# A change to a kernel

A Trainium2 kernel in raw Bass. Each change is traced through the code before it is run; then its result is given, and at the end why.

## The inputs

From the reference program:

~~~python
D_MODEL = 2048
BATCH = 1
SEQ = 256
DEPTH = 1
GRID_W = 64
D_MIX = D_MODEL
NH_A = 4
DH_A = D_MIX // 2 // NH_A
W_A = NH_A * DH_A
NH_B = 8
DH_B = (D_MIX - W_A) // NH_B
W_B = NH_B * DH_B
CHUNK = 64
WIN_ROWS_MAX = 8
WIN_COLS = 16
D_FF = ((8 * D_MODEL // 3 + 255) // 256) * 256
CONV_W = 3
N_MOD = 6
N_GATES = 4 * NH_A
IN_SIZES = (W_A, W_A, W_A, W_A, N_GATES, W_B, W_B, W_B)
IN_COLS = sum(IN_SIZES)
IN_SPLITS = tuple(int(s) for s in np.cumsum(IN_SIZES)[:-1])
EPS = 1e-6
DEPTH_2 = 2
N_MIXERS = 2
N_A = (DEPTH_2 + N_MIXERS - 1) // N_MIXERS
N_B = DEPTH_2 // N_MIXERS
NORM_EPS = 1e-6
SGU_BLOCK = 128
SGU_WIDTH = 2 * D_MODEL
SGU_GROUPS = 16
SGU_GROUP_DIM = SGU_WIDTH // SGU_GROUPS
MLA_HEADS = 16
Q_LORA_RANK = 448
KV_LORA_RANK = 512
QK_NOPE_DIM = 128
QK_ROPE_DIM = 64
V_HEAD_DIM = 128
MLA_WIDTH = MLA_HEADS * V_HEAD_DIM
ROPE_THETA = 10000.0
Q_BLOCK = 128
_drawn_inputs = setup_inputs
def setup_inputs(seed=0):
    out = dict(first_inputs(seed))
    for name, value in second_inputs(seed + 1).items():
        if name != "x":
            out[name + "_2"] = value
    return out
def setup_inputs(seed=0):
    import zlib
    import numpy as np
    out = dict(_drawn_inputs(seed))
    spreads = {}
    factors = {'g_norm1': 8.0,
     'g_head_a': 8.0,
     'rpb': 8.0,
     'g_norm2': 8.0,
     'conv_b': 8.0,
     'ada_b_2': 3.246,
     'post_g_2': 2.752,
     'sgu_norm_g_2': 6.012,
     'sgu_b_s_2': 5.077,
     'mla_q_norm_g_2': 8.0,
     'mla_kv_norm_g_2': 3.817}
    for name, (base, spread) in spreads.items():
        noise = np.random.default_rng([zlib.crc32(name.encode()), seed]).standard_normal(out[name].shape)
        drawn = base * np.exp(spread * noise) if base else spread * noise
        out[name] = __import__('jax').numpy.asarray(drawn.astype(out[name].dtype))
    for name, factor in factors.items():
        out[name] = (out[name] * factor).astype(out[name].dtype)
    return out
~~~

## The kernel

This version passes the check below. Parts that the changes do not touch are left out, as marked.

~~~python
from contextlib import ExitStack
import concourse.bass as bass
import numpy as np
from concourse import mybir
F32 = mybir.dt.float32
F32R = mybir.dt.float32r
ALU = mybir.AluOpType
ACT = mybir.ActivationFunctionType
AX = mybir.AxisListType
P = 128
D = 2048
KC = D // P
T = 256
# ... lines 14 to 24 left out
NH_B, DH_B = 8, 128
# ... lines 26 to 32 left out
MH, NOPE, ROPE, VD = 16, 128, 64, 128
# ... lines 34 to 47 left out
W_IN = ["ka", "qa", "va", "qb", "kb", "vb", "oa"]
# ... lines 49 to 66 left out
UNITS = 4
UCOLS = D // UNITS
APIECES = 8
APIECE = D // P // APIECES * UCOLS
FIRST_UNITS = 2 * UNITS
QUARTERS = 4
# ... lines 73 to 78 left out
ADA_SPANS = [("ka", 5, 11, 18), ("va", 0, 8, 15), ("qb", 0, 16, 28), ("vb", 0, 15, 19), ("w_out", 0, 13, 16),
             ("w_up0", 0, 40, 32), ("w_down0", 0, 32, 24), ("w_up1", 0, 44, 24), ("w_down1", 0, 26, 16), ("sgu_v", 3, 29, 40),
# ... lines 81 to 90 left out
BLOCK = 32
PCOL, _n = {}, 0
for _name, _cols in [("c", KC), ("c2", KC), ("bias", 12 * KC), ("g1", KC), ("ghead", 8), ("g2", KC),
                     ("conv", FC * 4), ("gfinal", KC), ("pre", 2 * KC), ("post", 2 * KC), ("gsgu", SC),
                     ("gq", 4), ("gkv", 4), ("bi", 1)]:
    PCOL[_name] = _n
    _n += _cols
NPAR = _n
# ... lines 99 to 105 stand in the diff
SPLIT_SOONER = [("w_up0", 0), ("lat", 0), ("sgu_v", 0), ("sgu_v", 1)]
H_NORMS = ["norm1", "norm2", "pre0", "pre1"]
A_STEPS = {("va", 7): ("scores", 0), ("qb", 1): ("mix", 0), ("qb", 3): ("norm", 0),
# ... lines 109 to 112 left out
B_WAVES = {("vb", 3): 0, ("vb", 4): 1, ("vb", 5): 2, ("vb", 7): 3, ("oa", 0): 4, ("oa", 1): 5, ("oa", 2): 6, ("oa", 3): 7,
           ("oa", 4): 8, ("oa", 5): 9}
# ... lines 115 to 122 left out
def build(nc, a):
    with ExitStack() as ctx:
# ... lines 125 to 151 left out
        ones = sb("ones", [P, P])
        rstd = sb("rstd", [P, T])
        o_ssq = cursor[0]
        ssq = sb("ssq", [P, 2, T])
        sqt = sb("sqt", [P, 2, T])
# ... lines 157 to 162 left out
        def work(name, shape, offset, dt=F32):
            return at_(name, shape, o_work + offset, dt)
# ... lines 165 to 177 left out
        ob = qb
        kb = work("kb", [P, 8, T], 9216)
        vb = work("vb", [P, TT, 1024], 11264)
        oa = work("oa", [P, 8, T], 0)
# ... lines 182 to 187 stand in the diff
        diag_a = at_("diag_a", [P, TT, P], o_nt)
        hf = at_("hf", [P, TT, DH_A], o_nt + 2 * T)
        bcol = at_("bcol", [P, 2, TT, GROW], o_ssq + 160)
        small_a = at_("small_a", [P, 4, 4], o_ssq + 304)
        wmask = at_("wmask", [P, GRID_W], o_ssq + 80)
        hb = sqt
# ... lines 194 to 197 left out
        ssqg = work("ssqg", [P, 2, T], 12288)
        sqtg = work("sqtg", [P, 2, T], 12800)
# ... lines 200 to 207 left out
        pre_bufs = [nt[:, 0:2, :], nt[:, 2:4, :], ssq[:, :, :], sqt[:, :, :]]
# ... lines 209 to 224 left out
        hd = [work(f"hd{j}", [P, 1408], o) for j, o in enumerate((0, 6144, 13568, 14976))]
# ... lines 226 to 229 left out
        v_lat = [at_(f"v_lat{g}", [P, TT, WCOLS], o) for g, o in enumerate((o_h + 4096, o_h + 5120, o_h + 6144, o_ssq))]
        pt = [work(f"pt{j}", [P, 384], o) for j, o in enumerate((1408, 7552))] + \
             [at_(f"pt{j}", [P, 384], o_nt + 384 * (j - 2)) for j in (2, 3)]
        pm = [ctx.enter_context(nc.psum_tensor(f"pm{b}", [P, 512], F32)) for b in range(2)]
        px = [ctx.enter_context(nc.psum_tensor(f"px{b}", [P, 512], F32)) for b in range(4)]
# ... lines 235 to 238 left out
        pn = px[0]
# ... lines 240 to 262 left out
        sq_ready = sem("sq_ready")
        sq_added = sem("sq_added")
# ... lines 265 to 267 left out
        ss_ready = sem("ss_ready")
        ms_ready = sem("ms_ready")
# ... lines 270 to 298 left out
        a_gated = sem("a_gated")
        mix_ready = sem("mix_ready")
# ... lines 301 to 306 left out
        b_num = sem("b_num")
        b_out = sem("b_out")
        mix_hi = sem("mix_hi")
# ... lines 310 to 319 left out
        sqg_ready = sem("sqg_ready")
        sqg_added = sem("sqg_added")
# ... lines 322 to 368 left out
        def pcol(name, c, rows=slice(0, P)):
            c = c + PCOL[name]
            return par[rows, c:c + 1] if isinstance(c, int) else par[rows, bass.ds(c, 1)]
# ... lines 372 to 380 left out
        def whole(ap):
            return ap.bitcast(F32)
        def both(ap):
            return lambda c: (ap[:, c, :], ap[:, c, 0:T])
# ... lines 385 to 411 left out
        def _(sp):
            sp.dma_start(par[:, :], a["par"]).then_inc(const_in, 16)
            sp.dma_start(flat(x[:, :, :]), a["x"]).then_inc(x_in, 16)
            def load_piece(q):
# ... lines 416 to 418 left out
                src = a["w_in"][q] if stage in W_IN else a[stage][j]
                sp.dma_start(raw[:, q % SLOTS, 0:elems(q)], src).then_inc(slot_full[q % SLOTS], 16)
# ... lines 421 to 437 left out
            sp.wait_ge(out_done, PAIRS * 16)
        @block.tensor
        def _(pe):
            def fold_group(n):
# ... lines 442 to 449 left out
                src = fold[:, s:s + count * UNITS, :].rearrange("p u (c j) -> p (u c) j", j=P // BLOCK)
# ... lines 451 to 454 left out
            def columns(stage, c, src, need=None, late=None, order=None):
# ... lines 456 to 459 left out
                for part in range(parts):
# ... lines 461 to 466 left out
                    for n_, k in enumerate(order or range(count)):
# ... lines 468 to 470 left out
                        last = part == parts - 1 and n_ == count - 1
# ... lines 472 to 490 left out
            def tokens(stage, blk, need=None, after=None, src=h):
                n, parts = UBASE[stage] + TT * blk, PARTS.get(stage, 4)
                for part in range(parts):
# ... lines 494 to 496 left out
                    for tt in range(TT):
# ... lines 498 to 500 left out
                        for k in range(4):
# ... lines 502 to 504 left out
                            h_hi, h_lo = src[:, kc, tt * P:(tt + 1) * P], src[:, kc, T + tt * P:T + (tt + 1) * P]
                            pe.matmul(dst[:, :], h_hi, wh[:, k, :], start=(kc == 0), stop=False, skip_group_check=True)
                            pe.matmul(dst[:, :], h_hi, wl[:, k, :], start=False, stop=False, skip_group_check=True)
                            mm = pe.matmul(dst[:, :], h_lo, wh[:, k, :], start=False, stop=(kc == 4 * parts - 1), skip_group_check=True)
# ... lines 509 to 522 left out
            def turn_row(q, meanwhile=None):
                if q:
                    pe.wait_ge(unit_taken, 2 * q)
                for v in (1, 0):
                    pe.wait_ge(row_copied, 2 * q + 2 - v)
                    for c in range(4):
                        j = 4 * v + c
                        pe.matmul(unit_bank[v][:, c:c + 1], row[0:1, j * P:(j + 1) * P], ones[0:1, 0:1], start=(c == 0), stop=False,
                                  skip_group_check=True)
# ... lines 532 to 534 left out
                for v in (1, 0):
                    for c in range(4):
                        j = 4 * v + c
# ... lines 538 to 560 stand in the diff
                if need is not None:
                    column_pair(stage, both(h), need)
                for c in range(2 if need is not None else 0, COLUMNS[stage][0]):
                    columns(stage, c, both(h))
            pe.wait_ge(ones_set, 1)
            for p in range(PAIRS):
                pe.wait_ge(x_sq, p + 1)
                for j in range(2):
                    mm = pe.matmul(pn[:, 0:T], ones[:, :], pre_bufs[p % 4][:, j, :], start=(p + j == 0), stop=(p + j == PAIRS))
                mm.then_inc(x_sq_taken if p < PAIRS - 1 else ss_ready, 1)
# ... lines 571 to 581 left out
            def column_part(c, q):
                pe.wait_ge(lo_ready, c + 1)
                wh, wl = halves(w_hi[:, c, :], KC), halves(w_lo[:, c, :], KC)
                for kc in range(4 * q, 4 * q + 4):
                    pe.wait_ge(h_ready, kc + 1)
                    hl, hi = both(h)(kc)
                    pe.matmul(ring[c][:, :], wh[:, kc, :], hl, start=(kc == 0), stop=False, skip_group_check=True)
                    mm = pe.matmul(ring[c][:, 0:T], wl[:, kc, :], hi, start=False, stop=(kc == KC - 1), skip_group_check=True)
# ... lines 590 to 639 left out
            def a_head_mix(hd_):
# ... lines 641 to 646 left out
                for tc in range(TT):
                    for d in range(2):
                        seen = range(tc + 1) if d == 0 else range(tc, TT)
                        for sc in seen:
                            first, last = sc == seen[0], sc == seen[-1]
                            probs = decay[:, d, sc * T + tc * P:sc * T + (tc + 1) * P]
                            pe.matmul(px[3][:, 2 * tc + d:2 * tc + d + 1], probs, ones[:, 0:1], start=first, stop=last)
                            mm = pe.matmul(px[1 + d][:, tc * DH_A:(tc + 1) * DH_A], probs, va[:, sc, hd_ * DH_A:(hd_ + 1) * DH_A],
                                           start=first, stop=last)
# ... lines 656 to 663 left out
            def b_wave(w):
                if 0 <= w - 1 < NH_B:
# ... lines 666 to 683 left out
                if w < NH_B:
# ... lines 685 to 688 left out
                    if w >= 4:
                        pe.wait_ge(b_out, w - 3)
                    for tt in range(TT):
                        mm = pe.matmul(px[w % 4][:, tt * T:(tt + 1) * T], qb[:, w, tt * P:(tt + 1) * P], kb[:, w, :],
# ... lines 693 to 699 stand in the diff
                    for sc in range(TT):
                        pe.transpose(px[1][:, sc * GROW:(sc + 1) * GROW], gates[0:GROW, 5, sc * P:(sc + 1) * P],
                                     ident[0:GROW, 0:GROW])
# ... lines 703 to 712 left out
            for part in W_IN:
# ... lines 714 to 716 left out
                else:
                    for c in range(8):
                        if part != "ka" or c >= len(FIRST_LOADS):
                            columns(part, c, both(h))
                        w_in_after(part, c)
            for c in range(KC):
# ... lines 723 to 729 stand in the diff
                if half == 0:
                    fold_group(2)
                for c in range(COLUMNS[down][0]):
# ... lines 733 to 740 stand in the diff
                s, r = g // 2 % 4, g % 2
                if g == 0:
                    pe.wait_ge(v_normed, 8)
# ... lines 744 to 754 left out
            for c in range(SC):
                columns("sgu_u", c, both(h))
# ... lines 757 to 761 left out
            for blk in range(TOKENS["sgu_out"]):
                tokens("sgu_out", blk, (lambda kc: pe.wait_ge(y_lo_ready, kc + 1)) if blk == 0 else None, src=y)
# ... lines 764 to 767 left out
            def pair_sum(p):
                buf = pre_bufs[p % 4]
                if p < PAIRS - 1:
                    pe.wait_ge(pre_added, p + 1)
                    pe.matmul(pn[:, 0:T], ones[:, :], buf[:, 0, :], start=(p == 0), stop=False).then_inc(pre_summed, 1)
                else:
                    pe.wait_ge(pre_sq, PAIRS)
                    for j in range(2):
                        mm = pe.matmul(pn[:, 0:T], ones[:, :], buf[:, j, :], start=False, stop=(j == 1))
                    mm.then_inc(ss_ready, 1)
# ... lines 778 to 783 left out
            pe.wait_ge(ms_ready, SUMS["finalg"])
# ... lines 785 to 802 left out
            def latent_squares():
# ... lines 804 to 806 left out
                mm.then_inc(ss_ready, 1)
# ... lines 808 to 810 left out
                mm.then_inc(ss_ready, 1)
# ... lines 812 to 836 left out
            pe.wait_ge(ms_ready, SUMS["q"])
            pe.wait_ge(fold_taken, 6)
            pe.wait_ge(kro_ready, 1)
            def project(hn, kcs):
                A, B, q = bank_a[hn % HBANKS], px[hn % HBANKS], piece("heads", hn)
                wh, wl = (halves(w[:, s, 0:4 * HEADW], 4) for w, s in ((w_hi, q % HSLOTS), (w_lo, q % SLOTS)))
                for kc in kcs:
# ... lines 844 to 850 left out
                    for dst, lo, c in ((A[:, 0:T], 0, 4 + kc), (A[:, T:2 * T], NOPE, 4 + kc), (B[:, 0:T], NOPE + 2 * ROPE, kc)):
                        cols = slice(lo, lo + P)
                        pe.matmul(dst, wh[:, kc, cols], lat_hl[:, c, 0:T], start=(kc == 0 and lo != NOPE), stop=False,
                                  skip_group_check=True)
# ... lines 855 to 874 left out
            def values(hn):
# ... lines 876 to 879 left out
                pe.matmul(A[:, P:T], v[:, 1, cols], pt[j][:, T:T + P], start=False, stop=True,
                          skip_group_check=True).then_inc(m_num, 1)
# ... lines 882 to 918 left out
            for p in range(PAIRS):
# ... lines 920 to 927 left out
        def _(act):
            chain = Chain(act, act_step)
            def split(q):
# ... lines 931 to 934 left out
                act.activation(w_hi[:, q % HSLOTS, 0:n], raw[:, q % SLOTS, 0:n], ACT.Copy).then_inc(hi_ready, 1)
# ... lines 936 to 938 left out
            def begin(stage, j=0, ahead=True):
                q = piece(stage, j)
                if ahead and q + AHEAD < TOTAL:
# ... lines 942 to 945 left out
            def first_half(stage, c, dst, src=None):
                act.wait_ge(piece_done, done(stage, c))
                act.activation(dst, bank(stage, c)[:, 0:T], ACT.Copy).then_inc(half_out, 1)
            def summed(stage, c):
                act.wait_ge(*freed(stage, c))
            def squares(name, p, src):
# ... lines 952 to 957 stand in the diff
            def modulate(norm, shift, chunks=range(KC)):
                k = H_NORMS.index(norm)
                for kc in chunks:
# ... lines 961 to 967 left out
            for p in range(PAIRS):
                if p >= 4:
                    act.wait_ge(x_sq_taken, p - 3)
                act.activation(pre_bufs[p % 4], x[:, 2 * p:2 * p + 2, :], ACT.Square).then_inc(x_sq, 1)
            act.wait_ge(mix_const_in, 16)
            act.activation(gw_hi[:, :], gw[:, :], ACT.Copy).then_inc(gw_hi_ready, 1)
            root("norm1")
            def copy_rows(q):
# ... lines 976 to 978 left out
                for v in (1, 0):
                    act.activation(row[0:1, v * UCOLS:(v + 1) * UCOLS], px[1 + v][0:1, :], ACT.Copy).then_inc(row_copied, 1)
# ... lines 981 to 1006 left out
            def a_head_squares(hd_):
                act.wait_ge(a_hf, hd_ + 1)
                for tc in range(TT):
                    sq = act.activation(hb[:, tc, :], hf[:, tc, :], ACT.Square, accum_out=small_a[:, 1, tc:tc + 1])
# ... lines 1011 to 1014 left out
            def gate_out(lo, hi):
                summed("oa", hi - 1)
                act.activation(oa[:, lo:hi, :], oa[:, lo:hi, :], ACT.Sigmoid).then_inc(oa_gated, hi - lo)
            def b_wave(w):
                if 0 <= w - 1 < NH_B:
# ... lines 1020 to 1023 left out
                    act.activation(flat(pt_b[hd_ % 2][:, :, :]), px[hd_ % 4][:, :], ACT.Copy).then_inc(b_ptsb, 1)
                if 0 <= w - 2:
                    act.wait_ge(b_num, w - 1)
                    act.activation(ob[:, w - 2, :], px[(w - 2) % 4][:, 0:T], ACT.Copy).then_inc(b_out, 1)
            def b_exponent(w):
                act.wait_ge(b_negmax, w + 1)
                j = w % 2
                for tt in range(TT):
# ... lines 1032 to 1039 stand in the diff
                if (part, j) == ("ka", 0):
                    split(3)
                begin(part, j, part != "ka" or j >= 2)
# ... lines 1043 to 1051 left out
                if (part, j) in B_WAVES and 0 < B_WAVES[part, j] <= NH_B:
                    b_exponent(B_WAVES[part, j] - 1)
                if (part, j) in A_SQUARES:
                    a_head_squares(A_SQUARES[part, j])
                if (part, j) == ("vb", 0):
                    act.wait_ge(rows_ready, 1)
# ... lines 1058 to 1064 stand in the diff
                        blk = j // 4
                        for tt in range(TT):
                            if tt == 0:
                                act.wait_ge(tokens_0, TBASE[part] + blk + 1)
                            else:
                                act.wait_ge(piece_done, piece(part, j + 1))
                            act.activation(dst[:, tt, blk * WCOLS:(blk + 1) * WCOLS], bank(part, TT * blk + tt)[:, :],
                                           ACT.Copy).then_inc(freed(part, TT * blk + tt)[0], 1)
# ... lines 1073 to 1080 stand in the diff
                if (part, j) in A_STEPS and A_STEPS[part, j][0] == "scores":
                    a_head_scores(A_STEPS[part, j][1])
                if (part, j) in A_SQUARES:
# ... lines 1084 to 1094 stand in the diff
                summed(stage, 2 * p + 1)
                squares(norm, p, src)
            for c in range(KC):
# ... lines 1098 to 1105 stand in the diff
                act.wait_ge(glu_ready, k + 1)
                act.activation(glu[:, k % FH, 0:T], conv[:, k % 2, :], ACT.Copy).then_inc(glu_hi_ready, 1)
            def final_squares(p):
                pair_squares("w_down1", "final", p, x_pair(p))
                if p:
                    act.wait_ge(sqg_added, p)
# ... lines 1112 to 1117 stand in the diff
                    k = half * FH + i
                    begin(up, 2 * i, ahead=(up, 2 * i) not in SPLIT_SOONER)
                    if i:
# ... lines 1121 to 1123 left out
                    summed(up, 2 * i)
                    if k >= 2:
                        act.wait_ge(glu_lo_ready, k - 1)
                    act.activation(conv[:, k % 2, :], gpad[:, k % 2, 0:T], ACT.Identity, bias=pcol("conv", k * 4 + 3),
                                   scale=pcol("conv", k * 4)).then_inc(tap_ready, 1)
# ... lines 1129 to 1131 left out
                for j in range(NPIECES[down]):
                    begin(down, j)
                    if j == 0:
# ... lines 1135 to 1142 stand in the diff
            act.activation(rs1[:, :], rs1[:, :], ACT.Sqrt).then_inc(std_ready, 1)
            for blk in range(TOKENS["sgu_v"]):
                for j in range(4):
# ... lines 1146 to 1159 left out
            def gelu_out(c):
                summed("sgu_u", c)
                act.activation(gu[:, c, :], gu[:, c, :], ACT.Gelu).then_inc(gu_ready, 1)
            for c in range(SC):
# ... lines 1164 to 1167 left out
                if c < 8:
# ... lines 1169 to 1171 left out
                    for r in range(2):
                        part = step // 4 * 4 + (step % 2 * 2 + r)
                        sq = act.activation(stmp[:, r, :], v_sgu[:, tt, part * 512:(part + 1) * 512], ACT.Square,
# ... lines 1175 to 1191 left out
            def y_high(c):
                act.wait_ge(y_ready, c + 1)
                act.activation(y[:, c, 0:T], ztmp[:, c % 4, :], ACT.Copy).then_inc(y_hi_ready, 1)
# ... lines 1195 to 1203 left out
            def row_squares(stage, junk, blk, first):
                parts = PARTS.get(stage, 4)
                for tt in range(TT):
# ... lines 1207 to 1215 left out
                    if blk == TOKENS[stage] - 1:
                        act.wait_ge(y_ms, first // 4 + tt + 1)
# ... lines 1218 to 1228 left out
            for p in range(PAIRS):
# ... lines 1230 to 1232 left out
                act.activation(pre_bufs[p % 4], x[:, 2 * p:2 * p + 2, :], ACT.Square).then_inc(pre_sq, 1)
# ... lines 1234 to 1243 left out
            for c in range(MH):
                begin("mla_z", c)
                if c == 0:
                    for free, n in last_freed("lat"):
                        act.wait_ge(free, n)
                    for part in range(2):
                        act.activation(lsq[:, 4 * part:4 * part + 4, :], lat[:, 4 * part:4 * part + 4, :], ACT.Square).then_inc(lat_sq, 1)
# ... lines 1251 to 1255 left out
                if c == 14:
                    act.wait_ge(kr_twice, 1)
                    act.activation(kro[:, :], px[1][:, T:2 * T], ACT.Copy).then_inc(kro_ready, 1)
                if c == 7:
                    for part in range(2):
                        act.wait_ge(lat_normed, part + 1)
                        act.activation(lat_hl[:, 4 * part:4 * part + 4, 0:T], lat[:, 4 * part:4 * part + 4, :], ACT.Copy).then_inc(lat_hi_ready, 1)
            gate_z(MH - 1)
            for g in range(TOKENS["mla_v"]):
                begin("mla_v", g)
                for tt in range(TT):
# ... lines 1267 to 1270 left out
                    act.activation(v_lat[g][:, tt, :], bank("mla_v", TT * g + tt)[:, :], ACT.Copy).then_inc(freed("mla_v", TT * g + tt)[0], 1)
            def projected(hn):
                j = hn % HBANKS
                act.wait_ge(piece_done, piece("heads", hn + 1))
                act.activation(qn[j], bank_a[j][:, 0:T], ACT.Copy).then_inc(m_qn, 1)
                act.activation(kn[j], px[j][:, 0:T], ACT.Copy).then_inc(m_proj, 1)
            def head_high(hn):
                act.wait_ge(head_free[hn % HBANKS], hn // HBANKS + 1)
                act.activation(h[:, hn, 0:T], zo[:, hn, :], ACT.Copy).then_inc(m_hi, 1)
# ... lines 1280 to 1287 left out
            def turned(hn):
                j = hn % HBANKS
                act.wait_ge(m_pt, hn + 1)
                act.activation(pt[j][:, :], px[j][:, 0:3 * P], ACT.Copy).then_inc(m_ptsb, 1)
# ... lines 1292 to 1310 left out
        def _(dve):
            chain = Chain(dve, dve_step)
            tt_ = dve.tensor_tensor
            ts_ = dve.tensor_scalar
            stt = dve.scalar_tensor_tensor
            def split(q):
                dve.wait_ge(hi_ready, q + 1)
                n = elems(q)
                tt_(w_lo[:, q % SLOTS, 0:n], raw[:, q % SLOTS, 0:n], whole(w_hi[:, q % HSLOTS, 0:n]),
                    ALU.subtract).then_inc(lo_ready, 1)
# ... lines 1321 to 1339 left out
            def take_group(n):
# ... lines 1341 to 1343 left out
                tt_(mods[:, cols], pv[:, 0:count * KC], par[:, PCOL["bias"] + v * KC:PCOL["bias"] + (v + count) * KC],
                    ALU.add).then_inc(fold_taken, 1)
                dve.wait_ge(fold_taken, n + 1)
            def take(q, v):
                dve.wait_ge(unit_summed, 2 * q + 2 - v)
                cols = slice(v * KC + 4 * q, v * KC + 4 * q + 4)
                tt_(mods[:, cols], unit_bank[v][:, 0:4], par[:, PCOL["bias"] + cols.start:PCOL["bias"] + cols.stop],
                    ALU.add).then_inc(unit_taken, 1)
                dve.wait_ge(unit_taken, 2 * q + 2 - v)
            def begin(stage, j=0, urgent=None, ahead=True):
                q = piece(stage, j)
                if ahead and q + AHEAD < TOTAL:
# ... lines 1356 to 1360 left out
            def second_half(stage, c, dst):
                dve.wait_ge(half_out, halved(stage, c))
                tt_(dst, dst, bank(stage, c)[:, T:2 * T], ALU.add).then_inc(freed(stage, c)[0], 1)
# ... lines 1364 to 1382 left out
            def first_low(q):
                for kc in range(4 * q, 4 * q + 4):
                    dve.wait_ge(hh_ready, kc + 1)
                    stt(h[:, kc, T:2 * T], nt[:, kc % 4, :], mod(SH1, kc), whole(h[:, kc, 0:T]), ALU.add, ALU.subtract).then_inc(h_ready, 1)
            def clear_squares(*more):
                for buf in more:
# ... lines 1389 to 1395 stand in the diff
                ts_(rstd[:, :], src[:, half * T:(half + 1) * T], 1.0 / width, EPS, ALU.mult, ALU.add).then_inc(ms_ready, 1)
                dve.wait_ge(std_ready, SUMS[name])
                chain.link(dve.reciprocal(dst[:, :], rstd[:, :]))
            def modulation(norm, g, gc, scale):
                chain.link(stt(gain[:, H_NORMS.index(norm), :], mods[:, scale * KC:(scale + 1) * KC], 1.0, pcols(g, KC, gc),
                               ALU.add, ALU.mult))
            def normed(norm, shift):
# ... lines 1403 to 1407 left out
                for kc in range(KC):
# ... lines 1409 to 1411 left out
                    stt(h[:, kc, T:2 * T], nt[:, kc % 4, :], mod(shift, kc), whole(h[:, kc, 0:T]), ALU.add, ALU.subtract).then_inc(h_ready, 1)
# ... lines 1413 to 1416 left out
            def residual(stage, c, gate):
                dve.wait_ge(piece_done, done(stage, c))
                xc, src = x[:, c, :], bank(stage, c)
                chain.link(stt(xc, src[:, 0:T], mod(gate, c), xc, ALU.mult, ALU.add))
                stt(xc, src[:, T:2 * T], mod(gate, c), xc, ALU.mult, ALU.add).then_inc(freed(stage, c)[0], 1)
            dve.memset(ones[:, :], 1.0).then_inc(ones_set, 1)
            dve.memset(gates[0:GROW, :, :], 0.0)
            dve.wait_ge(silu_c, 1)
            for q in range(QUARTERS):
                for k in K_DVE:
# ... lines 1427 to 1429 left out
                    if (q, k) == (0, 14):
                        dve.wait_ge(gw_hi_ready, 1)
                        tt_(gw_lo[:, :], gw[:, :], whole(gw_hi[:, :]), ALU.subtract).then_inc(gw_lo_ready, 1)
# ... lines 1433 to 1443 left out
            def gate_step(n):
# ... lines 1445 to 1456 left out
                elif n == 2:
# ... lines 1458 to 1461 left out
                    stt(neg_rows[G, T:2 * T], gates[G, 4, :], -1.0, gates[G, 6, :], ALU.mult, ALU.subtract).then_inc(rows_ready, 1)
# ... lines 1463 to 1465 left out
            def a_head_scores(hd_):
# ... lines 1467 to 1471 left out
                for d in range(2):
                    tt_(halves(decay[:, d, :]), over(px[1 + d][:, 0:T], 2), halves(mask_a[:, d, :]), ALU.add).then_inc(a_arg, 1)
# ... lines 1474 to 1476 left out
            def a_head_mix(hd_):
# ... lines 1478 to 1483 left out
                chain.link(tt_(norm, den, norm, ALU.max))
# ... lines 1485 to 1501 left out
            def a_head_norm(hd_):
                dve.wait_ge(a_turned, hd_ + 1)
                for ec in range(2):
                    ins = ts_(an[:, 2 * hd_ + ec, :], px[3][:, ec * T:(ec + 1) * T], pcol("ghead", 2 * hd_ + ec), None, ALU.mult)
# ... lines 1506 to 1524 left out
                chain.link(dve.tensor_reduce(small_b[:, j, 0, :], s_b[j][:, :, :], AX.X, ALU.max))
                ts_(small_b[:, j, 1, :], small_b[:, j, 0, :], -1.0, None, ALU.mult).then_inc(b_negmax, 1)
            def gated(p):
# ... lines 1528 to 1536 stand in the diff
                if (part, j) in A_STEPS and A_STEPS[part, j][0] == "norm":
                    a_head_diagonal(A_STEPS[part, j][1])
                if (part, j) == ("ka", 0):
                    split(3)
                begin(part, j, (lambda: b_scale(w - 1)) if 0 < w <= NH_B else None, part != "ka" or j >= 2)
                if (part, j) == ("qa", 0):
                    gate_step(3)
                if (part, j) == ("qa", 4):
                    dve.wait_ge(bias_in, 16)
# ... lines 1546 to 1561 stand in the diff
                if (part, j) in A_SQUARES:
# ... lines 1563 to 1572 stand in the diff
                begin("w_out", c)
                if c and c % 2 == 0:
                    add_squares("norm2", c // 2 - 1)
                residual("w_out", c, GA1)
            take_group(1)
            modulation("norm2", "g2", 0, SC2)
            split(piece(*GAP_SPLITS["norm2"]))
            rsqrt_mean("norm2", D)
            normed("norm2", SH2)
# ... lines 1582 to 1584 left out
            def glu_low(k):
                dve.wait_ge(glu_hi_ready, k + 1)
                tt_(glu[:, k % FH, T:2 * T], conv[:, k % 2, :], whole(glu[:, k % FH, 0:T]), ALU.subtract).then_inc(glu_lo_ready, 1)
            def final_squares(p):
                dve.wait_ge(sqg_ready, p + 1)
                tt_(ssqg[:, :, :], ssqg[:, :, :], sqtg[:, :, :], ALU.add).then_inc(sqg_added, 1)
                add_squares("final", p)
            for half in range(2):
                up, down = f"w_up{half}", f"w_down{half}"
                for i in range(FH):
                    k = half * FH + i
                    begin(up, 2 * i, ahead=(up, 2 * i) not in SPLIT_SOONER)
# ... lines 1597 to 1601 left out
                    chain.link(stt(conv[:, k % 2, :], gpad[:, k % 2, 1:T + 1], pcol("conv", k * 4 + 1), conv[:, k % 2, :], ALU.mult, ALU.add))
                    stt(conv[:, k % 2, :], gpad[:, k % 2, 2:T + 2], pcol("conv", k * 4 + 2), conv[:, k % 2, :], ALU.mult,
# ... lines 1604 to 1607 left out
                    tt_(conv[:, k % 2, :], conv[:, k % 2, :], uu[:, k % 2, :], ALU.mult).then_inc(glu_ready, 1)
                if half == 1:
                    clear_squares(ssqg)
                for j in range(NPIECES[down]):
                    begin(down, j)
                    if j == 0:
                        glu_low(half * FH + FH - 1)
                    if half == 1 and j and j % 4 == 0:
                        final_squares(j // 4 - 1)
# ... lines 1617 to 1625 left out
            dve.wait_ge(ss_ready, SUMS["finalg"])
            chain.link(ts_(rs1[:, :], pn[:, 0:T], EPS / D, EPS * EPS, ALU.mult, ALU.add))
            stt(rstd[:, :], pn[:, T:2 * T], 1.0 / D, rs1[:, :], ALU.mult, ALU.add).then_inc(ms_ready, 1)
            dve.wait_ge(std_ready, SUMS["final"])
            chain.link(dve.reciprocal(rstd[:, :], rstd[:, :]))
            normed("pre0", S0)
            ts_(rs1[:, :], pn[:, 0:T], 1.0 / D, EPS, ALU.mult, ALU.add).then_inc(ms_ready, 1)
# ... lines 1633 to 1636 left out
            for j in range(NPIECES["sgu_v"]):
                begin("sgu_v", j, ahead=("sgu_v", j) not in SPLIT_SOONER)
                if j == 0:
                    dve.wait_ge(std_ready, SUMS["finalg"])
# ... lines 1641 to 1650 left out
            def mixed_group(g):
# ... lines 1652 to 1659 left out
                tt_(gg, gg, halves(stmp[:, g % 2, :]), ALU.mult).then_inc(vm_taken, 1)
# ... lines 1661 to 1680 left out
            def y_product(c):
                dve.wait_ge(z_silu, c + 1)
                tt_(ztmp[:, c % 4, :], ztmp[:, c % 4, :], gu[:, c, :], ALU.mult).then_inc(y_ready, 1)
            def y_low(c):
                dve.wait_ge(y_hi_ready, c + 1)
                tt_(y[:, c, T:2 * T], ztmp[:, c % 4, :], whole(y[:, c, 0:T]), ALU.subtract).then_inc(y_lo_ready, 1)
# ... lines 1687 to 1693 left out
            def copy_out(stage, y_, n, first):
                dve.wait_ge(y_sq, first + n + 1)
                blk, tt = divmod(n, TT)
                dve.tensor_copy(y_[:, tt, blk * WCOLS:(blk + 1) * WCOLS], bank(stage, n)[:, :]).then_inc(freed(stage, n)[0], 1)
            def row_roots(stage, y_, dg, first):
                for tt in range(TT):
                    n = NUSES[stage] - TT + tt
                    dve.wait_ge(y_sq, first + n + 1)
# ... lines 1702 to 1705 left out
                    dve.wait_ge(y_std, first // 4 + tt + 1)
# ... lines 1707 to 1715 left out
            def pair_added(p):
                dve.wait_ge(pre_sq, p + 1)
                buf = pre_bufs[p % 4]
                tt_(buf[:, 0, :], buf[:, 0, :], buf[:, 1, :], ALU.add).then_inc(pre_added, 1)
# ... lines 1720 to 1743 left out
            for c in range(MH):
# ... lines 1745 to 1759 left out
                if c == 7:
                    for part in range(2):
                        k = slice(4 * part, 4 * part + 4)
                        dve.wait_ge(lat_hi_ready, part + 1)
                        tt_(lat_hl[:, k, T:2 * T], lat[:, k, :], whole(lat_hl[:, k, 0:T]), ALU.subtract).then_inc(lat_lo_ready, 1)
                if c == 11:
# ... lines 1766 to 1768 left out
                    tt_(kr1, kr1, krt, ALU.add).then_inc(kr_ready, 1)
            for g in range(TOKENS["mla_v"]):
                begin("mla_v", g)
            def rope_products(hn):
                j = hn % HBANKS
                dve.wait_ge(m_qn, hn + 1)
                tt_(qr[j], bank_a[j][:, T:2 * T], turn, ALU.mult).then_inc(m_rope, 1)
            def head_out(hn):
                j = hn % HBANKS
                dve.wait_ge(m_num, hn + 1)
                tt_(zo[:, hn, :], zo[:, hn, :], bank_a[j][:, 0:T], ALU.mult).then_inc(head_free[j], 1)
            def head_low(hn):
                dve.wait_ge(m_hi, hn + 1)
                tt_(h[:, hn, T:2 * T], zo[:, hn, :], whole(h[:, hn, 0:T]), ALU.subtract).then_inc(o_ready, 1)
# ... lines 1783 to 1822 left out
            for p in range(PAIRS):
                dve.wait_ge(y_turned, PAIRS + p + 1)
                post_pair(p, px[p % 4]).then_inc(out_ready, 1)
def constants():
# ... lines 1827 to 1837 left out
    half = ROPE // 2
# ... lines 1839 to 1864 left out
def lay_out(i):
# ... lines 1866 to 1908 left out
    for half in range(2):
# ... lines 1910 to 1915 left out
    for half in range(2):
# ... lines 1917 to 1920 left out
    first = ada[:, 0:2 * D].reshape(KC, P, 2, QUARTERS, UCOLS).transpose(3, 0, 1, 2, 4).reshape(-1, P, APIECE)
# ... lines 1922 to 1955 left out
~~~

## The check

Each version is built for the chip and then run in the instruction-level simulator with its race detector on. The run must end, and the outputs must be finite and agree with the reference within bounds. A version can fail by a data race, a semaphore race, a deadlock, NaN or inf, wrong values, a read of memory that it has not written, or a refusal by the build. The simulator fills memory that was never written with NaN and refuses most reads of bytes that still belong to an earlier tile.

## Change 1, to the kernel above

~~~diff
--- before.py
+++ after.py
@@ -99,7 +99,7 @@
 PAIRS = KC // 2
 NORMS = ["norm2", "final"]
 ADDED = {n: (PAIRS - 1) * (i + 1) for i, n in enumerate(NORMS)}
-SQUARED = {n: PAIRS * (i + 1) for i, n in enumerate(NORMS)}
+SQUARED = {n: (PAIRS + 1) * (i + 1) for i, n in enumerate(NORMS)}
 SUMS = {n: i + 1 for i, n in enumerate(["norm1", "norm2", "final", "finalg", "pre1", "kv", "q"])}
 PRE0_SPLITS = {9: 3}
 GAP_SPLITS = {"norm2": ("w_up0", 2), "pre0": ("sgu_v", 2), "pre1": ("lat", 2)}
@@ -182,6 +182,9 @@
         s_b = [work(f"s_b{j}", [P, TT, T], 4096 + 512 * j) for j in range(2)]
         pt_b = [work(f"pt_b{j}", [P, TT, T], 5120 + 512 * j) for j in range(2)]
         hx = work("hx", [P, 6, 2 * T], 4096, F32R)
+        hx2 = work("hx2", [P, 2, 2 * T], 9216, F32R)
+        og = [work("og0", [P, 4, 2 * T], 11264, F32R), work("og1", [P, 2, 2 * T], 10240, F32R)]
+        ahead = [hx[:, 0:2, :], hx[:, 2:4, :], hx[:, 4:6, :], hx2, og[0][:, 0:2, :], og[0][:, 2:4, :], og[1], h[:, 6:8, :]]
         decay = work("decay", [P, 2, 2 * T], 13312)
         neg_rows = work("neg_rows", [P, 2 * T], 14336)
         bias_b = work("bias_b", [P, NH_B * 6, GRID_W], 14848)
@@ -538,23 +541,24 @@
                         mm = pe.matmul(unit_bank[v][:, c:c + 1], acc_first[:, q % 2, j * P:(j + 1) * P], ones[:, 0:1], start=False, stop=True,
                                        skip_group_check=True)
                     mm.then_inc(unit_summed, 1)
-            def sum_squares(name, half=0):
-                total, last = (ssqg, sqtg) if half else (ssq, sqt)
-                if half:
-                    pe.wait_ge(sqg_added, PAIRS - 1)
-                else:
-                    pe.wait_ge(sq_added, ADDED[name])
-                if SUMS[name] - half > 1:
-                    pe.wait_ge(ms_ready, SUMS[name] - half - 1)
+            def sum_squares(halves_):
+                first = True
+                for name, half in halves_:
+                    if SUMS[name] - half > 1:
+                        pe.wait_ge(ms_ready, SUMS[name] - half - 1)
+                for name, half in halves_:
+                    pe.wait_ge(*((sqg_added, PAIRS - 1) if half else (sq_added, ADDED[name])))
+                    for j in range(2):
+                        pe.matmul(pn[:, half * T:(half + 1) * T], ones[:, :], (ssqg if half else ssq)[:, j, :], start=first, stop=False,
+                                  skip_group_check=True)
+                        first = False
                 for j in range(2):
-                    pe.matmul(pn[:, half * T:(half + 1) * T], ones[:, :], total[:, j, :], start=(j == 0), stop=False)
-                if half:
-                    pe.wait_ge(sqg_ready, PAIRS)
-                else:
-                    pe.wait_ge(sq_ready, SQUARED[name])
-                for j in range(2):
-                    mm = pe.matmul(pn[:, half * T:(half + 1) * T], ones[:, :], last[:, j, :], start=False, stop=(j == 1))
-                mm.then_inc(ss_ready, 1)
+                    for name, half in halves_:
+                        pe.wait_ge(*((sqg_ready, PAIRS + j) if half else (sq_ready, SQUARED[name] - 1 + j)))
+                        mm = pe.matmul(pn[:, half * T:(half + 1) * T], ones[:, :], (sqtg if half else sqt)[:, j, :], start=False,
+                                       stop=(j == 1), skip_group_check=True)
+                        if j == 1:
+                            mm.then_inc(ss_ready, 1)
             def h_needed(norm):
                 return lambda kc: pe.wait_ge(h_ready, H_NORMS.index(norm) * KC + kc + 1)
             def stage_columns(stage, need=None):
@@ -693,7 +697,7 @@
                                        start=True, stop=True)
                     mm.then_inc(b_scores, 1)
             def mixed(kc):
-                return both(hx)(kc - 8) if 8 <= kc < 14 else both(h)(kc)
+                return both(ahead[(kc // 2 + 4) % 8])(kc % 2)
             def w_in_after(part, j):
                 if (part, j) == ("ka", 7):
                     pe.wait_ge(rows_ready, 1)
@@ -723,7 +727,7 @@
                 columns("w_out", c, mixed, (lambda g: pe.wait_ge(mix_ready, 2 * (g + 1))) if c == 0 else None,
                         order=[*range(8, KC), *range(8)] if c == 0 else None)
             fold_group(1)
-            sum_squares("norm2")
+            sum_squares([("norm2", 0)])
             for half in range(2):
                 up, down = f"w_up{half}", f"w_down{half}"
                 stage_columns(up, h_needed("norm2") if half == 0 else None)
@@ -733,8 +737,7 @@
                     need = (lambda g: pe.wait_ge(glu_lo_ready, half * FH + min(4 * g + 4, FH))) if c == 0 else None
                     columns(down, c, both(glu), need)
             fold_group(3)
-            sum_squares("final")
-            sum_squares("finalg", 1)
+            sum_squares([("final", 0), ("finalg", 1)])
             for blk in range(TOKENS["sgu_v"]):
                 tokens("sgu_v", blk, h_needed("pre0") if blk == 0 else None)
             def mix_group(g):
@@ -952,6 +955,10 @@
                 if p:
                     act.wait_ge(sq_added, p + ADDED[name] - (PAIRS - 1))
                 act.activation(flat(sqt[:, :, :]), src, ACT.Square).then_inc(sq_ready, 1)
+            def last_square(name, j):
+                if j == 0:
+                    act.wait_ge(sq_added, ADDED[name])
+                act.activation(sqt[:, j, :], x[:, KC - 2 + j, :], ACT.Square).then_inc(sq_ready, 1)
             def root(name):
                 act.wait_ge(ms_ready, SUMS[name])
                 act.activation(rstd[:, :], rstd[:, :], ACT.Sqrt).then_inc(std_ready, 1)
@@ -1032,8 +1039,9 @@
                     ex = act.activation(s_b[j][:, tt, :], s_b[j][:, tt, :], ACT.Exp, bias=small_b[:, j, 1, tt:tt + 1],
                                         accum_out=small_b[:, j, 2, tt:tt + 1])
                 ex.then_inc(b_exp, 1)
-            def mix_high(dst, src, c):
-                act.activation(dst, src[:, c:c + 2, :], ACT.Copy).then_inc(mix_hi, 1)
+            def mix_high(n):
+                src = (ob if n < 4 else oa)[:, 2 * (n % 4):2 * (n % 4) + 2, :]
+                act.activation(ahead[n][:, :, 0:T], src, ACT.Copy).then_inc(mix_hi, 1)
             w_in_dst = {"ka": ka, "qa": qa, "va": va, "oa": oa, "qb": qb, "kb": kb, "vb": vb}
             for part, j in W_IN_PIECES:
                 dst = w_in_dst[part]
@@ -1058,7 +1066,9 @@
                 if (part, j) == ("oa", 6):
                     gate_out(0, 6)
                 if (part, j) == ("oa", 7):
-                    mix_high(hx[:, 4:6, 0:T], ob, 4)
+                    for p in range(3):
+                        act.wait_ge(a_gated, p + 1)
+                        mix_high(4 + p)
                     gate_out(6, 7)
                 if part in TOKENS:
                     if j % 4 == 3:
@@ -1073,8 +1083,9 @@
                 else:
                     first_half(part, j, dst[:, j, :])
                 if (part, j) == ("oa", 6):
-                    mix_high(hx[:, 0:2, 0:T], ob, 0)
-                    mix_high(hx[:, 2:4, 0:T], ob, 2)
+                    act.wait_ge(b_out, NH_B)
+                    for p in range(4):
+                        mix_high(p)
                 if (part, j) == ("qa", 0):
                     act.wait_ge(bcol_ready, 1)
                     act.activation(flat(bcol[:, 1, :, :]), flat(bcol[:, 1, :, :]), ACT.Exp).then_inc(ecol_ready, 1)
@@ -1084,11 +1095,9 @@
                     a_head_root(A_SQUARES[part, j])
                 if (part, j) in B_WAVES:
                     b_wave(B_WAVES[part, j])
-            mix_high(h[:, 14:16, 0:T], ob, 6)
             gate_out(7, 8)
-            for p in range(4):
-                act.wait_ge(a_gated, p + 1)
-                mix_high(h[:, 2 * p:2 * p + 2, 0:T], oa, 2 * p)
+            act.wait_ge(a_gated, 4)
+            mix_high(7)
             def x_pair(p):
                 return flat(x[:, 2 * p:2 * p + 2, :])
             def pair_squares(stage, norm, p, src):
@@ -1098,8 +1107,11 @@
                 begin("w_out", c)
                 if c and c % 2 == 0:
                     pair_squares("w_out", "norm2", c // 2 - 1, x_pair(c // 2 - 1))
+            summed("w_out", KC - 2)
+            last_square("norm2", 0)
             split(piece(*GAP_SPLITS["norm2"]))
-            pair_squares("w_out", "norm2", PAIRS - 1, x_pair(PAIRS - 1))
+            summed("w_out", KC - 1)
+            last_square("norm2", 1)
             root("norm2")
             modulate("norm2", SH2)
             def glu_high(k):
@@ -1112,6 +1124,12 @@
                 for j in range(2):
                     sg = act.activation(sqtg[:, j, :], x[:, 2 * p + j, :], ACT.Square, scale=pcol("gfinal", 2 * p + j))
                 sg.then_inc(sqg_ready, 1)
+            def last_final_squares(j):
+                summed("w_down1", KC - 2 + j)
+                last_square("final", j)
+                if j == 0:
+                    act.wait_ge(sqg_added, PAIRS - 1)
+                act.activation(sqtg[:, j, :], x[:, KC - 2 + j, :], ACT.Square, scale=pcol("gfinal", KC - 2 + j)).then_inc(sqg_ready, 1)
             for half in range(2):
                 up, down = f"w_up{half}", f"w_down{half}"
                 for i in range(FH):
@@ -1135,8 +1153,9 @@
                         glu_high(half * FH + FH - 1)
                     if half == 1 and j and j % 4 == 0:
                         final_squares(j // 4 - 1)
+            last_final_squares(0)
             split(piece(*GAP_SPLITS["pre0"]))
-            final_squares(PAIRS - 1)
+            last_final_squares(1)
             root("final")
             modulate("pre0", S0)
             act.wait_ge(ms_ready, SUMS["finalg"])
@@ -1389,7 +1408,7 @@
                     dve.memset(flat(buf[:, :, :]), 0.0)
                 chain.link(dve.memset(flat(ssq[:, :, :]), 0.0))
             def add_squares(name, p):
-                dve.wait_ge(sq_ready, p + 1 + SQUARED[name] - PAIRS)
+                dve.wait_ge(sq_ready, p + 1 + SQUARED[name] - (PAIRS + 1))
                 tt_(ssq[:, :, :], ssq[:, :, :], sqt[:, :, :], ALU.add).then_inc(sq_added, 1)
             def rsqrt_mean(name, width, half=0, dst=rstd, src=pn):
                 dve.wait_ge(ss_ready, SUMS[{"final": "finalg", "kv": "q"}.get(name, name)])
@@ -1528,9 +1547,10 @@
                 dve.wait_ge(oa_gated, 2 * p + 2)
                 pair = oa[:, 2 * p:2 * p + 2, :]
                 tt_(pair, pair, an[:, 2 * p:2 * p + 2, :], ALU.mult).then_inc(a_gated, 1)
-            def mix_low(dst, src, c, n):
-                dve.wait_ge(mix_hi, n)
-                tt_(dst[:, :, T:2 * T], src[:, c:c + 2, :], whole(dst[:, :, 0:T]), ALU.subtract).then_inc(mix_ready, 1)
+            def mix_low(n):
+                src = (ob if n < 4 else oa)[:, 2 * (n % 4):2 * (n % 4) + 2, :]
+                dve.wait_ge(mix_hi, n + 1)
+                tt_(ahead[n][:, :, T:2 * T], src, whole(ahead[n][:, :, 0:T]), ALU.subtract).then_inc(mix_ready, 1)
             w_in_dst = {"ka": ka, "qa": qa, "oa": oa, "qb": qb, "kb": kb}
             for part, j in W_IN_PIECES:
                 w = B_WAVES.get((part, j), 0)
@@ -1546,16 +1566,17 @@
                     dve.wait_ge(wmask_in, 16)
                     chain.link(tt_(bias_b[:, :, :], bias_b[:, :, :], over(wmask[:, :], NH_B * 6), ALU.add))
                 if (part, j) == ("oa", 7):
-                    mix_low(hx[:, 4:6, :], ob, 4, 3)
+                    for n in range(3, 7):
+                        mix_low(n)
                 if part not in TOKENS:
                     second_half(part, j, w_in_dst[part][:, j, :])
                 if part == "ka" and 1 <= j < 4:
                     gate_step(j - 1)
                 if (part, j) == ("oa", 6):
-                    mix_low(hx[:, 0:2, :], ob, 0, 1)
-                    mix_low(hx[:, 2:4, :], ob, 2, 2)
                     for p in range(3):
                         gated(p)
+                    for n in range(3):
+                        mix_low(n)
                 if (part, j) in A_STEPS:
                     step, k = A_STEPS[part, j]
                     {"scores": a_head_scores, "mix": a_head_mix, "norm": a_head_norm}[step](k)
@@ -1563,10 +1584,8 @@
                     a_head_mean(A_SQUARES[part, j])
                 if (part, j) in B_WAVES and B_WAVES[part, j] < NH_B:
                     b_arguments(B_WAVES[part, j])
-            mix_low(h[:, 14:16, :], ob, 6, 4)
             gated(3)
-            for p in range(4):
-                mix_low(h[:, 2 * p:2 * p + 2, :], oa, 2 * p, 5 + p)
+            mix_low(7)
             clear_squares()
             take_group(0)
             for c in range(KC):
~~~

### Trace

1. Hunks in order.
 - `SQUARED`: nine counts per norm (9, 18).
 - New views `hx2`, `og0`, `og1` over work offsets 9216 to 13312, and the list `ahead` of eight pair buffers, the last `h[:, 6:8, :]`.
 - PE `sum_squares` takes a list, with two halves of bank `pn` in one group.
 - PE `mixed` indexes `ahead`; the two `sum_squares` calls change.
 - ACT: new `last_square`; `mix_high(n)`, with calls moved into (oa,6), (oa,7) and the tail; the last pair of norm2 is squared by chunk; new `last_final_squares`.
 - DVE: `add_squares` base; `mix_low(n)`, with calls moved in the same way.

2. `SQUARED`. Pairs 0 to 6 give `sq_ready` seven increments and `last_square` two: 9 for norm2, 18 after final. `add_squares` waits `p + 1 + SQUARED[name] - (PAIRS + 1)`: 1..7 for norm2, 10..16 for final. PE waits `SQUARED[name] - 1 + j`: 8 then 9, and 17 then 18. All increments come from ACT in order. The counts agree.

3. Offsets, in fp32 words. `hx` is 6*512 = 3072, so 4096..7168. `hx2` is 1024: 9216..10240. `og1` is 10240..11264. `og0` is 2048: 11264..13312. `kb` is 8*256 = 2048: 9216..11264, and `vb` is 11264..13312. `decay` starts at 13312, so it is not touched. `ssqg` and `sqtg` (12288..13312) lie under `og0`. No storage grows; these are views.

4. Are `kb` and `vb` dead when ACT writes the new views? In (oa,6) ACT does `act.wait_ge(b_out, NH_B)`. `B_WAVES` gives (oa,5) wave 9, and in it ACT copies `ob[:, 7]` after `act.wait_ge(b_num, 8)` and increments `b_out` to 8. Head 7's value matmuls on PE read `vb` and precede `b_num` 8; the scores of wave 7 read `kb` and come earlier on PE, whose matmuls complete in program order by the Trainium skill's TensorE page. So `hx2`, `og1` and `og0` are written after the last reads. The same wait covers `s_b` and `pt_b` under `hx`, since the last exponents and transposes precede `b_num` 8, and also orders the `ob` copy before ACT reads it.

5. Could another live buffer sit in 9216..13312? Some work definitions are left out. Anything of the A branch that lives through `oa` would already have been overwritten when `kb` and `vb` were filled. Buffers of the feed-forward part are written after norm2, which waits for all of w_out. `clear_squares(ssqg)` follows those stages too. No printed line conflicts.

6. Index map. `ahead[(kc // 2 + 4) % 8]`: kc 8 gives 0, kc 10 gives 1, kc 14 gives 11 % 8 = 3, kc 0 gives 4, kc 4 gives 6 (`og1`), kc 6 gives 7 (`h[:, 6:8]`). Entries 0..3 come from `ob` pairs 0..3 and 4..7 from `oa` pairs 0..3. This is the old mapping of chunks (8 and up `ob`, below 8 `oa`).
 Column 0 runs in order 8..15, 0..7 with `mix_ready >= 2 * (g + 1)`. DVE issues `mix_low` 0..7 in order, so group 0 needs 2, group 1 needs 4, group 2 (kc 0..3, entries 4 and 5) needs 6, group 3 needs 8. The lines that call `need` are left out, but the order of pairs is unchanged.

7. Deadlock in the oa tail? Counting by hand:
 - ACT (oa,6): `gate_out(0, 6)` raises `oa_gated` to 6, then the first half, then `mix_high` 0..3 makes `mix_hi` 4.
 - DVE (oa,6): second half, `gated` 0..2 (waits 2, 4, 6), then `mix_low` 0..2 (waits 1..3).
 - ACT (oa,7): `begin`, then `a_gated` 1..3 and `mix_high` 4..6, `mix_hi` 7; then `gate_out(6, 7)`, then the first half of column 7.
 - DVE (oa,7): `begin` needs `hi_ready` from ACT's `begin`, which precedes the waits; `mix_low` 3..6 wait 4..7; then the second half.
 - Tail: ACT `gate_out(7, 8)`, wait `a_gated` 4, `mix_high(7)`; DVE `gated(3)` then `mix_low(7)` with wait 8.
 Every wait is met by something issued earlier on the other queue. `A_STEPS` has no entry at (oa,6), so no cycle appears there.

8. Data order for the mixes. `gated` writes `oa` in place on DVE and `mix_low` reads it on the same engine. The VectorE page warns that such a read needs a semaphore; the chain `a_gated` to ACT's wait to `mix_hi` to DVE's wait provides it. `mix_low` reads the rounded half after the same `mix_hi`.

9. `h[:, 6:8]` is an operand of the oa columns. May ACT write it while PE reads it? `gate_out(7, 8)` calls `summed("oa", 7)`, the DVE release after the column was done on PE. `mix_high(7)` follows on ACT, so the reads are over. `mix_low(7)` waits for `mix_hi` 8.

10. Legality. The new tensors are `F32R` as `hx` is, so PE sees the same dtype. Slices of slices follow the form of `pre_bufs[p % 4][:, j, :]`. `ahead` as a parameter of `begin` shadows only inside that function. Whether `h` is bound before the list is built is in left-out lines; other offsets such as `o_h` are used nearby, and `h` is not a work view in the printed ones.

11. `last_square("norm2", 0)`. `summed("w_out", 14)` follows the second `stt` of `residual`, so `x[:, 14]` is final. `sq_added >= 7` holds only after `add_squares` 6 (issued at c = 14) has read `sqt`, so both halves may be overwritten. `split` then runs, and chunk 15 follows its own `summed`. DVE's `residual` of 15 does not wait for that ACT split, and the w_out splits were issued by the loop's `begin` calls. No cycle.

12. Final: `sq_added >= 14` and `sqg_added >= 7` guard `sqt` and `sqtg`. The counts of `sqg_ready` are 7 + 2 = 9, while PE waits `PAIRS + j` = 8, 9. DVE's `final_squares` uses 1..7. ACT order is sq 17, sqg 8, split, sq 18, sqg 9; PE asks 17, 8, 18, 9. They match, and chunk 14 or 15 goes through one PE read each after its count.

13. `pn` group. For `[("final", 0), ("finalg", 1)]` the first matmul has start True on columns 0:256; by the Trainium skill's PSUM page that clears bits over the whole bank. The second accumulates on the same columns; the first of half 1 has start False and finds clear bits on 256:512, so it overwrites, and later ones add. No second start clears half 0. One start per bank is the page's named idiom, with disjoint columns.
 `ms_ready` waits: norm2 1, final 2, finalg 4 - 1 - 1 = 2, so PE does not wait for its own result. `ss_ready` goes to 3 and then 4 at j = 1; DVE waits for 4 before reading either half, so no bank conflict with the reader.

14. Weighing. The riskiest new access is ACT's write of `og0` over `vb` (and `hx2`, `og1` over `kb`); `act.wait_ge(b_out, NH_B)` closes it. The merged PSUM group is second, closed by the single start. What remains is hidden layout and names. The forecast is a pass.

Verdict before the run: it passes the check (chance of passing: 87 in 100).

### Result

The version passed the check. It also gave the right result on a Trainium2 chip.

## Why change 1 passed

A near version failed with a data race:

~~~text
RaceCondition: Single-core race (core 0)
READ(qb_82) without proper synchronization with prior op WRITE(qb_82) which is Activation instruction #284, but this READ is only synchronized with Activation instructions through #283.
Prior Instruction I-15350 : ACT Activation wait:S[b_num]>=8 out=[dt.float32@qb_82_set+1792:[[2048, 128], [1, 256]]] in=[dt.float32@px3_set:[[512, 128], [1, 256]], 0, 1, 0] func=ActivationFunctionType.Copy  update:S[b_out]++1
Current Instruction I-15363 : ACT Activation out=[dt.float32r@hx2_91_set:[[1024, 128], [512, 2], [1, 256]]] in=[dt.float32@qb_82_set+1536:[[2048, 128], [1, 512]], 0, 1, 0] func=ActivationFunctionType.Copy  update:S[mix_hi]++1
~~~

From that version to this one:

~~~diff
--- before.py
+++ after.py
@@ -1084,4 +1084,5 @@
                     first_half(part, j, dst[:, j, :])
                 if (part, j) == ("oa", 6):
+                    act.wait_ge(b_out, NH_B)
                     for p in range(4):
                         mix_high(p)
~~~

The weakest place is `mix_high(3)` in ACT's (oa,6) step. It reads `ob[:, 6:8]` soon after ACT's own `b_wave(9)` in (oa,5) wrote `ob[:, 7]`. The writer ends in `.then_inc(b_out, 1)`, and `act.wait_ge(b_out, NH_B)` makes ACT wait for that completion, the eighth, before `mix_high(0)` to `mix_high(3)`.

The near version lacks only that wait. Its message names the pair: the write at `qb_82` offset 1792, which is 7*256, by I-15350, and the read of 512 words from 1536, which is 6*256, into `hx2_91` by I-15363. The read was synchronized only through Activation #283, and the writer is #284.

The deciding rule is from the message: the checker does not take issue order on ACT as completion. The Trainium skill's VectorE page likewise warns that same-engine order does not make a read after a write safe, and names a ScalarE accumulator case; it does not measure this copy pair.

Before the change, the same `ob` pair was read in the tail, after the (oa,7) step and just before `gate_out(7, 8)`.

The merged `pn` group also holds: one `start` for the bank, then disjoint column halves.

The trace in hindsight. The decisive clause closes step 4: the wait "also orders the `ob` copy before ACT reads it". Step 14 ranks wrongly: for the write over `vb` and `kb` it says "`act.wait_ge(b_out, NH_B)` closes it". ACT had already passed `act.wait_ge(b_num, w - 1)` with w = 9, so 8, which covers those reads; the message shows that wait on I-15350. What the `b_out` wait alone is shown to close is the `ob` read. The other recounted numbers stand. Steps 5, 7 and 10 leaned on left-out work views, A steps and the binding of `h`; the pass settles the binding and, for the simulator's run, the other two.

To carry over. When a copy is moved earlier on an engine's queue, check whether it reads what that same engine has just written, and look for a wait on the writer's completion semaphore between them.
